# A change to a kernel

A Trainium2 kernel in Tile. Each change is traced through the code before it is run; then its result is given, and at the end why.

## The reference

~~~python
import numpy as np
def setup_inputs():
    batch, seq, dim = 16, 512, 1024
    num_loras = 8
    return {
        "x": np.random.randn(batch, seq, dim).astype(np.float32),
        "router_weights": np.random.randn(dim, num_loras).astype(np.float32),
    }
def reference(x: np.ndarray, router_weights: np.ndarray) -> np.ndarray:
    logits = np.matmul(x, router_weights)
    exp_logits = np.exp(logits - np.max(logits, axis=-1, keepdims=True))
    return (exp_logits / np.sum(exp_logits, axis=-1, keepdims=True)).astype(np.float32)
import numpy as _np_drawn
_drawn = setup_inputs
def setup_inputs():
    _np_drawn.random.seed(160462276)
    return _drawn()
~~~

## The kernel

This version passes the check below.

~~~python
from contextlib import ExitStack
import concourse.bass as bass
import concourse.tile as tile
from concourse import bass_utils, mybir
from concourse.masks import make_identity
from concourse._compat import with_exitstack
@with_exitstack
def kernel_body(
    ctx: ExitStack,
    tc: tile.TileContext,
    x: bass.AP,
    router_weights: bass.AP,
    out: bass.AP,
):
    nc = tc.nc
    P = 128
    B, S, D = x.shape
    D2, N = router_weights.shape
    assert D2 == D
    M = B * S
    KO = D // P
    J = M // P
    x_rows = x.rearrange("b s d -> (b s) d").rearrange("(p j) d -> p j d", p=P)
    out_rows = out.rearrange("b s n -> (b s) n").rearrange("(p j) n -> p j n", p=P)
    fp32 = mybir.dt.float32
    bf16 = mybir.dt.bfloat16
    Exp = mybir.ActivationFunctionType.Exp
    X = mybir.AxisListType.X
    ALU = mybir.AluOpType
    LOADS = [1, 1, 2] + [4] * 14 + [2, 1, 1]
    GROUPS = [8] * 7 + [4, 2, 1, 1]
    assert sum(LOADS) == J and sum(GROUPS) == J
    STORES = {6: (0, 56), len(GROUPS) - 1: (56, J)}
    const = ctx.enter_context(tc.tile_pool(name="const", bufs=1))
    xpool = ctx.enter_context(tc.tile_pool(name="x", bufs=1))
    xtp = ctx.enter_context(tc.tile_pool(name="xT", bufs=4))
    sm = ctx.enter_context(tc.tile_pool(name="sm", bufs=2))
    psum_t = ctx.enter_context(tc.tile_pool(name="psum_t", bufs=4, space=bass.MemoryType.PSUM))
    psum_l = ctx.enter_context(tc.tile_pool(name="psum_l", bufs=3, space=bass.MemoryType.PSUM))
    x_of = []
    with tc.manual_schedule():
        identity = const.tile([P, P], bf16)
        w_f32 = const.tile([P, KO, N], fp32)
        w_bf = const.tile([P, KO, N], bf16)
        outv = const.tile([P, J, N], fp32)
        nc.sync.dma_start(
            out=w_f32[:],
            in_=router_weights.rearrange("(ko ki) n -> ki ko n", ki=P),
        )
        j0 = 0
        for i, r in enumerate(LOADS):
            xb = xpool.tile([P, r, D], bf16, name=f"x_{i}", tag=f"x_{i}")
            nc.gpsimd.dma_start(out=xb[:], in_=x_rows[:, j0:j0 + r, :])
            x_of += [(xb, k) for k in range(r)]
            j0 += r
            if i == 0:
                make_identity(nc, identity)
        nc.vector.tensor_copy(out=w_bf[:], in_=w_f32[:])
        group_of = [(g, k) for g, n in enumerate(GROUPS) for k in range(n)]
        first = [sum(GROUPS[:g]) for g in range(len(GROUPS))]
        logits = {}
        pend = None
        def project(j, xT):
            g, k = group_of[j]
            if k == 0:
                logits[g] = psum_l.tile([P, GROUPS[g], N], fp32, name="lg")
            for ko in range(KO):
                nc.tensor.matmul(
                    logits[g][:, k, :],
                    lhsT=xT[:, ko, :],
                    rhs=w_bf[:, ko, :],
                    start=(ko == 0),
                    stop=(ko == KO - 1),
                )
            if k == GROUPS[g] - 1:
                softmax(g)
        def softmax(g):
            n, a = GROUPS[g], first[g]
            lg = logits.pop(g)
            mx = sm.tile([P, n, 1], fp32, name="mx")
            nc.vector.reduce_max(mx[:, :, 0], lg[:], axis=X)
            ex = sm.tile([P, n, N], fp32, name="ex")
            nc.vector.tensor_tensor(
                out=ex[:], in0=lg[:], in1=mx[:].broadcast_to([P, n, N]), op=ALU.subtract
            )
            ev = sm.tile([P, n, N], fp32, name="ev")
            nc.scalar.activation(ev[:], ex[:], func=Exp)
            ssum = sm.tile([P, n, 1], fp32, name="ssum")
            nc.vector.reduce_sum(ssum[:, :, 0], ev[:], axis=X)
            inv = sm.tile([P, n, 1], fp32, name="inv")
            nc.vector.reciprocal(inv[:], ssum[:])
            nc.vector.tensor_tensor(
                out=outv[:, a:a + n, :], in0=ev[:], in1=inv[:].broadcast_to([P, n, N]), op=ALU.mult
            )
            if g in STORES:
                lo, hi = STORES[g]
                nc.sync.dma_start(out=out_rows[:, lo:hi, :], in_=outv[:, lo:hi, :])
        for j in range(J):
            xb, k = x_of[j]
            pt = psum_t.tile([P, KO, P], bf16, name="pt")
            for ko in range(KO):
                nc.tensor.transpose(pt[:, ko, :], xb[:, k, ko * P:(ko + 1) * P], identity[:])
            xT = xtp.tile([P, KO, P], bf16, name="xT")
            nc.vector.tensor_copy(out=xT[:], in_=pt[:])
            if pend is not None:
                project(*pend)
            pend = (j, xT)
        project(*pend)
_INS = ['x', 'router_weights']
_OUTS = [((16, 512, 8), 'float32')]
def kernel(**inputs):
    import numpy as _np
    import concourse.bacc as _bacc
    import concourse.tile as _tile
    from concourse import mybir as _mybir
    from concourse.bass_utils import run_bass_kernel_spmd as _run
    nc = _bacc.Bacc("TRN2", target_bir_lowering=False, num_devices=1)
    arrays, args = {}, []
    for name in _INS:
        a = _np.ascontiguousarray(inputs[name])
        if a.dtype.kind in "iu":
            a = a.astype(_np.int64)
        arrays[f"in_{name}_dram"] = a
        args.append(nc.dram_tensor(f"in_{name}_dram", a.shape, _mybir.dt.from_np(a.dtype), kind="ExternalInput").ap())
    for i, (shape, dtype) in enumerate(_OUTS):
        dt = _mybir.dt.from_np(_np.dtype(dtype))
        args.append(nc.dram_tensor(f"out_{i}_dram", shape, dt, kind="ExternalOutput").ap())
    with _tile.TileContext(nc) as tc:
        kernel_body(tc, *args)
    r = _run(nc, [arrays], core_ids=[0])
    got = tuple(r.results[0][f"out_{i}_dram"] for i in range(len(_OUTS)))
    return got[0]
~~~

## The check

Each version is built for the chip and then run in the instruction-level simulator with its race detector on. The run must end, and the outputs must be finite and agree with the reference within bounds. A version can fail by a data race, a semaphore race, a deadlock, NaN or inf, wrong values, a read of memory that it has not written, or a refusal by the build. The simulator fills memory that was never written with NaN and refuses most reads of bytes that still belong to an earlier tile. Tile gives a tile its slot at its first write; tiles of one tag take their slots in the order in which the code first writes them, while other ready work may be reordered; a deadlock over slots is found when the kernel is built.

## Change 1, to the kernel above

~~~diff
--- before.py
+++ after.py
@@ -1,8 +1,8 @@
+import copy
 from contextlib import ExitStack
 import concourse.bass as bass
 import concourse.tile as tile
 from concourse import bass_utils, mybir
-from concourse.masks import make_identity
 from concourse._compat import with_exitstack
 @with_exitstack
 def kernel_body(
@@ -27,85 +27,335 @@
     Exp = mybir.ActivationFunctionType.Exp
     X = mybir.AxisListType.X
     ALU = mybir.AluOpType
-    LOADS = [1, 1, 2] + [4] * 14 + [2, 1, 1]
-    GROUPS = [8] * 7 + [4, 2, 1, 1]
-    assert sum(LOADS) == J and sum(GROUPS) == J
-    STORES = {6: (0, 56), len(GROUPS) - 1: (56, J)}
-    const = ctx.enter_context(tc.tile_pool(name="const", bufs=1))
-    xpool = ctx.enter_context(tc.tile_pool(name="x", bufs=1))
-    xtp = ctx.enter_context(tc.tile_pool(name="xT", bufs=4))
-    sm = ctx.enter_context(tc.tile_pool(name="sm", bufs=2))
-    psum_t = ctx.enter_context(tc.tile_pool(name="psum_t", bufs=4, space=bass.MemoryType.PSUM))
-    psum_l = ctx.enter_context(tc.tile_pool(name="psum_l", bufs=3, space=bass.MemoryType.PSUM))
-    x_of = []
-    with tc.manual_schedule():
-        identity = const.tile([P, P], bf16)
-        w_f32 = const.tile([P, KO, N], fp32)
-        w_bf = const.tile([P, KO, N], bf16)
-        outv = const.tile([P, J, N], fp32)
-        nc.sync.dma_start(
-            out=w_f32[:],
-            in_=router_weights.rearrange("(ko ki) n -> ki ko n", ki=P),
-        )
-        j0 = 0
+    LOADS = [4] * 13 + [2, 2, 2] + [1] * 5
+    PIECES = [4, 2, 2]
+    G = 8
+    TRIPS = 29
+    LOOP_T = 2 * TRIPS
+    ALONE = 3
+    DONE = 56
+    assert sum(LOADS) == J - 1 and sum(PIECES) == KO
+    VN, SN = 5, 3
+    place = [16640]
+    def sb(name, shape, dtype):
+        size = mybir.dt.size(dtype)
+        for n in shape[1:]:
+            size *= n
+        at = place[0]
+        place[0] = -(-(at + size) // 64) * 64
+        return nc.alloc_sbuf_tensor_at(name, shape, dtype, offset=at).ap()
+    def ps(name, shape, dtype):
+        return nc.alloc_psum_tensor(name, shape, dtype).ap()
+    with tc.tile_critical():
+        X_AT = place[0]
+        xa = sb("x_all", [P, J, D], bf16)
+        x_f32 = sb("x_f32", [P, LOADS[0], D], fp32)
+        identity = sb("identity", [P, P], bf16)
+        ident = sb("ident", [P, P], fp32)
+        w8 = sb("w8", [KO, P, N], fp32)
+        w_bf = sb("w_bf", [P, KO, N], bf16)
+        outv = sb("outv", [P, J, N], fp32)
+        filler = sb("filler", [P, 512], bf16)
+        xTv = [sb(f"xTv{i}", [P, VN, P], bf16) for i in range(2)]
+        xTs = [sb(f"xTs{i}", [P, SN, P], bf16) for i in range(2)]
+        xTz = [sb(f"xTz{i}", [P, n, P], bf16) for i, n in enumerate(PIECES)]
+        mx = [sb(f"mx{i}", [P, G, 1], fp32) for i in range(2)]
+        ex = [sb(f"ex{i}", [P, G, N], fp32) for i in range(2)]
+        ev = [sb(f"ev{i}", [P, G, N], fp32) for i in range(2)]
+        ssum = [sb(f"ssum{i}", [P, G, 1], fp32) for i in range(2)]
+        inv = [sb(f"inv{i}", [P, G, 1], fp32) for i in range(2)]
+        low = sb("low", [P, ALONE], fp32)
+        ev3 = sb("ev3", [P, ALONE, N], fp32)
+        sum3 = sb("sum3", [P, ALONE, 1], fp32)
+        inv3 = sb("inv3", [P, ALONE, 1], fp32)
+        LG_AT = 0x2000000
+        lg = ps("lg", [P, 2, G, 64], fp32)
+        ptv = [ps(f"ptv{i}", [P, 8, P], bf16) for i in range(2)]
+        pts = [ps(f"pts{i}", [P, 8, P], bf16) for i in range(2)]
+        spare = ps("spare", [P, 512], fp32)
+        extra = ps("extra", [P, 8, 64], fp32)
+        sem = tc.alloc_semaphore
+        s_f = [sem(f"s_f{i}") for i in range(2)]
+        s_w = sem("s_w")
+        s_ld = [sem(f"s_ld{i}") for i in range(len(LOADS))]
+        s_z = [sem(f"s_z{i}") for i in range(len(PIECES))]
+        s_cast = sem("s_cast")
+        s_m = sem("s_m")
+        s_d = sem("s_d")
+        s_id = sem("s_id")
+        s_idb = sem("s_idb")
+        s_fill = sem("s_fill")
+        s_wt = sem("s_wt")
+        s_wb = sem("s_wb")
+        s_xr = sem("s_xr")
+        s_tv = sem("s_tv")
+        s_ts = sem("s_ts")
+        s_cv = [sem(f"s_cv{i}") for i in range(2)]
+        s_cs = [sem(f"s_cs{i}") for i in range(2)]
+        s_zt = [sem(f"s_zt{i}") for i in range(len(PIECES))]
+        s_zc = [sem(f"s_zc{i}") for i in range(len(PIECES))]
+        s_p = sem("s_p")
+        s_ex = sem("s_ex")
+        s_ev = sem("s_ev")
+        s_low = sem("s_low")
+        s_e3 = sem("s_e3")
+        s_out = sem("s_out")
+        s_st = [sem(f"s_st{i}") for i in range(2)]
+        first = [sum(LOADS[:i]) for i in range(len(LOADS))]
+        load_of = [i for i, r in enumerate(LOADS) for _ in range(r)]
+        cols = [sum(PIECES[:i]) for i in range(len(PIECES))]
+        sp = nc.sync
+        for i in range(2):
+            sp.dma_start(
+                out=x_f32[:, 2 * i:2 * i + 2, :], in_=x_rows[:, 2 * i:2 * i + 2, :]
+            ).then_inc(s_f[i], 16)
+        for k in range(LOADS[0]):
+            sp.wait_ge(s_cast, k + 1).then_inc(s_xr, 1)
+        for i in range(1, len(LOADS)):
+            n = min(LOADS[i], LOOP_T + 1 - first[i])
+            if n > 0:
+                sp.wait_ge(s_ld[i], 16).then_inc(s_xr, n)
+        sp.wait_ge(s_z[0], 16)
+        sp.wait_ge(s_out, DONE // G)
+        sp.dma_start(out=out_rows[:, 0:DONE, :], in_=outv[:, 0:DONE, :]).then_inc(s_st[0], 16)
+        sp.wait_ge(s_out, DONE // G + 2)
+        sp.dma_start(out=out_rows[:, DONE:J, :], in_=outv[:, DONE:J, :]).then_inc(s_st[1], 16)
+        for s in s_st:
+            sp.wait_ge(s, 16)
         for i, r in enumerate(LOADS):
-            xb = xpool.tile([P, r, D], bf16, name=f"x_{i}", tag=f"x_{i}")
-            nc.gpsimd.dma_start(out=xb[:], in_=x_rows[:, j0:j0 + r, :])
-            x_of += [(xb, k) for k in range(r)]
-            j0 += r
-            if i == 0:
-                make_identity(nc, identity)
-        nc.vector.tensor_copy(out=w_bf[:], in_=w_f32[:])
-        group_of = [(g, k) for g, n in enumerate(GROUPS) for k in range(n)]
-        first = [sum(GROUPS[:g]) for g in range(len(GROUPS))]
-        logits = {}
-        pend = None
-        def project(j, xT):
-            g, k = group_of[j]
-            if k == 0:
-                logits[g] = psum_l.tile([P, GROUPS[g], N], fp32, name="lg")
-            for ko in range(KO):
-                nc.tensor.matmul(
-                    logits[g][:, k, :],
-                    lhsT=xT[:, ko, :],
-                    rhs=w_bf[:, ko, :],
-                    start=(ko == 0),
-                    stop=(ko == KO - 1),
+            if i:
+                nc.gpsimd.dma_start(
+                    out=xa[:, first[i]:first[i] + r, :], in_=x_rows[:, first[i]:first[i] + r, :]
+                ).then_inc(s_ld[i], 16)
+            if i == 2:
+                nc.gpsimd.memset(ident, 0.0).then_inc(s_m, 1)
+                nc.gpsimd.wait_ge(s_m, 1)
+                nc.gpsimd.affine_select(
+                    out=ident, in_=ident, compare_op=ALU.not_equal, fill=1.0, base=0,
+                    pattern=[[-1, P]], channel_multiplier=1,
+                ).then_inc(s_id, 1)
+                nc.gpsimd.memset(filler, 0.5).then_inc(s_fill, 1)
+        for i, n in enumerate(PIECES):
+            c = slice(cols[i] * P, (cols[i] + n) * P)
+            nc.gpsimd.dma_start(out=xa[:, J - 1, c], in_=x_rows[:, J - 1, c]).then_inc(s_z[i], 16)
+        pe = nc.tensor
+        r_x = [pe.alloc_register(f"rx{c}") for c in range(KO)]
+        r_l = pe.alloc_register("rl")
+        for c, r in enumerate(r_x):
+            pe.reg_mov(r, X_AT + D * 2 + c * P * 2 + (P - 1) * 2)
+        pe.reg_mov(r_l, LG_AT)
+        def at(ap, like, r):
+            return mybir.RegisterAccessPattern(
+                ap=ap, dtype=like.dtype, memsetref=like.tensor.name + "_set",
+                regref=r.name, is_regloc_offset=False, reg_ap_offset=r.name,
+                const_ap_offset=0, const_sub_tensor_id=0,
+            )
+        def again(like, **k):
+            return pe.add_instruction(copy.replace(like, name=f"I-{nc.next_id()}", **k))
+        def turn_ap(b, c):
+            return (ptv if c < VN else pts)[b][:, c if c < VN else c - VN, :]
+        def chunk(b, c):
+            return xTv[b][:, c, :] if c < VN else xTs[b][:, c - VN, :]
+        def loop_turn(b):
+            for c in range(KO):
+                if c == 0:
+                    pe.wait_ge(s_xr, 1).then_inc(s_xr, -1)
+                t = again(
+                    turn_like,
+                    ins=(turn_like.ins[0], at([[J * D, P], [1, P]], xa, r_x[c])),
+                    outs=(pe.lower_ap(turn_ap(b, c), opt=False),),
                 )
-            if k == GROUPS[g] - 1:
-                softmax(g)
-        def softmax(g):
-            n, a = GROUPS[g], first[g]
-            lg = logits.pop(g)
-            mx = sm.tile([P, n, 1], fp32, name="mx")
-            nc.vector.reduce_max(mx[:, :, 0], lg[:], axis=X)
-            ex = sm.tile([P, n, N], fp32, name="ex")
-            nc.vector.tensor_tensor(
-                out=ex[:], in0=lg[:], in1=mx[:].broadcast_to([P, n, N]), op=ALU.subtract
+                if c == VN - 1:
+                    t.then_inc(s_tv, 1)
+                if c == KO - 1:
+                    t.then_inc(s_ts, 1)
+            for c in range(KO):
+                pe.reg_add(r_x[c], r_x[c], D * 2)
+        def turn(j):
+            for c in range(KO):
+                t = pe.transpose(turn_ap(j % 2, c), xa[:, j, c * P:(c + 1) * P], identity)
+                if c == VN - 1:
+                    t.then_inc(s_tv, 1)
+                if c == KO - 1:
+                    t.then_inc(s_ts, 1)
+            return t
+        def multiply(b, dst):
+            for c in range(KO):
+                if c == 0:
+                    pe.wait_ge(s_cv[b], 1).then_inc(s_cv[b], -1)
+                if c == VN:
+                    pe.wait_ge(s_cs[b], 1).then_inc(s_cs[b], -1)
+                if dst is None:
+                    m = again(
+                        mult_like,
+                        ins=(
+                            pe.lower_ap(w_bf[:, c, :], opt=False),
+                            pe.lower_ap(chunk(b, c), opt=False, for_matmul_weights=True),
+                        ),
+                        outs=(at([[2 * G * 64, P], [1, N]], lg, r_l),),
+                        start_tensor_calc=(c == 0),
+                        stop_tensor_calc=(c == KO - 1),
+                    )
+                else:
+                    m = pe.matmul(
+                        dst, lhsT=chunk(b, c), rhs=w_bf[:, c, :],
+                        start=(c == 0), stop=(c == KO - 1),
+                    )
+                if c == KO - 1:
+                    m.then_inc(s_p, 1)
+            if dst is None:
+                pe.reg_add(r_l, r_l, 256)
+                pe.reg_alu(r_l, r_l, -4097, ALU.bitwise_and)
+        def fill():
+            return pe.matmul(spare, lhsT=filler[:, 0:P], rhs=filler, start=True, stop=True)
+        w_ps = extra[:, 0:N, 0:KO]
+        pe.wait_ge(s_id, 1)
+        pe.wait_ge(s_w, 16)
+        for n in range(N):
+            t = pe.transpose(w_ps[:, n, :], w8[:, :, n], ident[0:KO, 0:KO])
+        t.then_inc(s_wt, 1)
+        pe.wait_ge(s_fill, 1)
+        mult_like = fill().ins
+        pe.wait_ge(s_idb, 1)
+        pe.wait_ge(s_xr, 1).then_inc(s_xr, -1)
+        turn_like = pe.transpose(turn_ap(0, 0), xa[:, 0, 0:P], identity).ins
+        turn(0)
+        pe.wait_ge(s_wb, 1)
+        with pe.Fori(0, TRIPS):
+            loop_turn(1)
+            multiply(0, None)
+            fill()
+            loop_turn(0)
+            multiply(1, None)
+            fill()
+        def dst_of(j):
+            if j < J - ALONE:
+                return lg[:, (j // G) % 2, j % G, 0:N]
+            return (lg[:, 0, 0, 0:N], extra[:, 0, 0:N], lg[:, 1, G - 1, 0:N])[j - J + ALONE]
+        for j in range(LOOP_T, J - 2):
+            pe.wait_ge(s_ld[load_of[j + 1]], 16)
+            turn(j + 1)
+            multiply(j % 2, dst_of(j))
+        z_bank = [pts[1][:, 0:PIECES[0], :], ptv[1][:, 0:PIECES[1], :], ptv[0][:, 0:PIECES[2], :]]
+        Z_ORDER = (0, 1, 2)
+        def turn_piece(i):
+            pe.wait_ge(s_z[i], 16)
+            for c in range(PIECES[i]):
+                k = (cols[i] + c) * P
+                t = pe.transpose(z_bank[i][:, c, :], xa[:, J - 1, k:k + P], identity)
+            t.then_inc(s_zt[i], 1)
+        turn_piece(0)
+        turn_piece(1)
+        multiply((J - 2) % 2, dst_of(J - 2))
+        turn_piece(2)
+        todo = [(i, c) for i in Z_ORDER for c in range(PIECES[i])]
+        for k, (i, c) in enumerate(todo):
+            if c == 0:
+                pe.wait_ge(s_zc[i], 1)
+            m = pe.matmul(
+                dst_of(J - 1), lhsT=xTz[i][:, c, :], rhs=w_bf[:, cols[i] + c, :],
+                start=(k == 0), stop=(k == KO - 1),
             )
-            ev = sm.tile([P, n, N], fp32, name="ev")
-            nc.scalar.activation(ev[:], ex[:], func=Exp)
-            ssum = sm.tile([P, n, 1], fp32, name="ssum")
-            nc.vector.reduce_sum(ssum[:, :, 0], ev[:], axis=X)
-            inv = sm.tile([P, n, 1], fp32, name="inv")
-            nc.vector.reciprocal(inv[:], ssum[:])
-            nc.vector.tensor_tensor(
-                out=outv[:, a:a + n, :], in0=ev[:], in1=inv[:].broadcast_to([P, n, N]), op=ALU.mult
-            )
-            if g in STORES:
-                lo, hi = STORES[g]
-                nc.sync.dma_start(out=out_rows[:, lo:hi, :], in_=outv[:, lo:hi, :])
-        for j in range(J):
-            xb, k = x_of[j]
-            pt = psum_t.tile([P, KO, P], bf16, name="pt")
-            for ko in range(KO):
-                nc.tensor.transpose(pt[:, ko, :], xb[:, k, ko * P:(ko + 1) * P], identity[:])
-            xT = xtp.tile([P, KO, P], bf16, name="xT")
-            nc.vector.tensor_copy(out=xT[:], in_=pt[:])
-            if pend is not None:
-                project(*pend)
-            pend = (j, xT)
-        project(*pend)
+        m.then_inc(s_p, 1)
+        act = nc.scalar
+        act.dma_start(
+            out=w8, in_=router_weights.rearrange("(ko ki) n -> ko ki n", ko=KO)
+        ).then_inc(s_w, 16)
+        for k in range(LOADS[0]):
+            if k % 2 == 0:
+                act.wait_ge(s_f[k // 2], 16)
+            act.copy(xa[:, k, :], x_f32[:, k, :]).then_inc(s_cast, 1)
+        def power(g, n):
+            act.wait_ge(s_ex, g + 1)
+            act.activation(ev[g % 2][:, 0:n, :], ex[g % 2][:, 0:n, :], func=Exp).then_inc(s_ev, 1)
+        def power_alone(k):
+            act.wait_ge(s_low, k + 1)
+            act.activation(
+                ev3[:, k, :], dst_of(J - ALONE + k), func=Exp, bias=low[:, k:k + 1]
+            ).then_inc(s_e3, 1)
+        def act_copy(j):
+            act.wait_ge(s_ts, j + 1)
+            act.copy(xTs[j % 2], pts[j % 2][:, 0:SN, :]).then_inc(s_cs[j % 2], 1)
+        for j in range(J - 2):
+            act_copy(j)
+            if j >= G and j % G == 1:
+                power(j // G - 1, G)
+        power(DONE // G, J - ALONE - DONE)
+        power_alone(0)
+        act_copy(J - 2)
+        act.wait_ge(s_zt[0], 1)
+        act.copy(xTz[0], z_bank[0]).then_inc(s_zc[0], 1)
+        power_alone(1)
+        power_alone(2)
+        dve = nc.vector
+        dve.wait_ge(s_id, 1)
+        dve.tensor_copy(out=identity, in_=ident).then_inc(s_idb, 1)
+        dve.wait_ge(s_wt, 1)
+        dve.tensor_copy(out=w_bf, in_=w_ps.rearrange("p n ko -> p ko n")).then_inc(s_wb, 1)
+        def dve_copy(j):
+            dve.wait_ge(s_tv, j + 1)
+            dve.tensor_copy(out=xTv[j % 2], in_=ptv[j % 2][:, 0:VN, :]).then_inc(s_cv[j % 2], 1)
+        def group(g, n):
+            b = g % 2
+            rows = lg[:, b, 0:n, 0:N]
+            def peak():
+                dve.wait_ge(s_p, g * G + n)
+                dve.reduce_max(mx[b][:, 0:n, 0], rows, axis=X).then_inc(s_d, 1)
+            def diff():
+                dve.wait_ge(s_d, 3 * g + 1)
+                dve.tensor_tensor(
+                    out=ex[b][:, 0:n, :], in0=rows, in1=mx[b][:, 0:n, :].broadcast_to([P, n, N]),
+                    op=ALU.subtract,
+                ).then_inc(s_ex, 1)
+            def total():
+                dve.wait_ge(s_ev, g + 1)
+                dve.reduce_sum(ssum[b][:, 0:n, 0], ev[b][:, 0:n, :], axis=X).then_inc(s_d, 1)
+            def recip():
+                dve.wait_ge(s_d, 3 * g + 2)
+                dve.reciprocal(inv[b][:, 0:n, :], ssum[b][:, 0:n, :]).then_inc(s_d, 1)
+            def scale():
+                dve.wait_ge(s_d, 3 * g + 3)
+                dve.tensor_tensor(
+                    out=outv[:, g * G:g * G + n, :], in0=ev[b][:, 0:n, :],
+                    in1=inv[b][:, 0:n, :].broadcast_to([P, n, N]), op=ALU.mult,
+                ).then_inc(s_out, 1)
+            return [peak, diff, total, recip, scale]
+        def low_alone(k):
+            dve.wait_ge(s_p, J - ALONE + k + 1)
+            dve.reduce_max(
+                low[:, k:k + 1], dst_of(J - ALONE + k), axis=X, negate=True
+            ).then_inc(s_low, 1)
+        def dve_piece(i):
+            dve.wait_ge(s_zt[i], 1)
+            dve.tensor_copy(out=xTz[i], in_=z_bank[i]).then_inc(s_zc[i], 1)
+        later = []
+        for j in range(J - 2):
+            dve_copy(j)
+            if j >= G and j % G == 0:
+                later += group(j // G - 1, G)
+            if later:
+                later.pop(0)()
+        assert not later
+        later = group(DONE // G, J - ALONE - DONE)
+        later.pop(0)()
+        later.pop(0)()
+        low_alone(0)
+        dve_copy(J - 2)
+        later.pop(0)()
+        dve_piece(1)
+        dve_piece(2)
+        low_alone(1)
+        low_alone(2)
+        for f in later:
+            f()
+        dve.wait_ge(s_e3, ALONE)
+        dve.reduce_sum(sum3[:, :, 0], ev3, axis=X).then_inc(s_d, 1)
+        dve.wait_ge(s_d, 3 * (DONE // G + 1) + 1)
+        dve.reciprocal(inv3, sum3).then_inc(s_d, 1)
+        dve.wait_ge(s_d, 3 * (DONE // G + 1) + 2)
+        dve.tensor_tensor(
+            out=outv[:, J - ALONE:J, :], in0=ev3, in1=inv3.broadcast_to([P, ALONE, N]), op=ALU.mult
+        ).then_inc(s_out, 1)
 _INS = ['x', 'router_weights']
 _OUTS = [((16, 512, 8), 'float32')]
 def kernel(**inputs):
~~~

### Trace

**1. The diff, in order.**
- Imports: `copy` in, `make_identity` out.
- Pools and `manual_schedule` give way to one `tile_critical` with hand-placed SBUF from byte 16640 and PSUM `lg`, `ptv`, `pts`, `spare`, `extra`. Tile's waits go with them; hand semaphores replace them.
- SP: fp32 loads of rows 0-3, `s_xr` credits, two stores.
- Pool: cast loads into `xa`, `ident`, `filler`, row 63 in pieces.
- PE: weight transposes, a 29-trip loop on registers `r_x`, `r_l`, a static tail.
- ACT: `w8` load, casts, `pts` copies, exps.
- DVE: `identity`, `w_bf`, `ptv` copies, softmax.

**2. Space.** `xa` is 131072 B and ends at 147712; `x_f32` ends at 164096; everything ends near 180 KB, far below 224 KiB. PSUM: `lg` 4096 B is 2 banks, `ptv` 2, `pts` 2, `spare` 1, `extra` 1, exactly 8. `LG_AT` assumes that `lg`, allocated first, starts at the PSUM base 0x2000000; the allocator's lines are not printed.

**3. Set-up writers.** `ident`: memset, `wait_ge(s_m, 1)`, `affine_select`, `s_id`, on which PE and DVE both wait. `w8` [8,128,8] is guarded by `s_w`. Transposing `w8[:, :, n]` puts W[ko·128+p, n] in `w_ps[p, n, ko]`; the copy after `s_wt` yields `w_bf[p, ko, n]`, the old layout. `s_wb` precedes the loop, `s_fill` the first `fill()`, `s_idb` the first bf16 transpose. Cast DMAs are on Pool, and Pool touches no PSUM.

**4. Do `s_xr` credits match rows?** Casts give 4. Loads 1-12 give 48, loads 13-15 give 6, load 16 (first 58) gives min(1, 59−58) = 1, load 17 gives 0. The total is 59. PE takes one for row 0 and 58 in the loop: rows 0-58. SP grants in row order, each after `s_cast` or a full 16 on that load's own semaphore, so a passed wait for row j implies at least j+1 credits, hence row j landed. PE's decrements are not ordered against SP's later increments, yet any interleaving gives the same guarantee, since one queue makes all increments. Rows 59-62 wait on `s_ld[17..20]` directly.

**5. The address `X_AT + D*2 + c*P*2 + (P-1)*2`.** Does it read 127 elements too far with `[1, P]`? It replaces `ins[1]`, the slot that `multiply` lowers with `for_matmul_weights=True`. The Trainium skill's page "TensorE: Matmul & The Clock Gate" writes a transpose as `in.T @ identity`, so the data is the stationary operand, and it gives the fast weight load's chunk step as negative, which fits a load from the last column downward. The register then points at the last element of row 1, chunk c, and `reg_add(…, D*2)` advances a row. The lowering of a register pattern is not printed, so this is consistent but not proved.

**6. Double buffers.** PE order: turn 0; trip 0: turn 1, multiply 0, turn 2, multiply 1; trip 14: turns 29, 30, multiplies 28, 29; trip 28: turns 57, 58, multiplies 56, 57. Turn j+2 overwrites `ptv[b]` and `pts[b]` after multiply j passed `s_cv[b]` and `s_cs[b]`, which the copies raise on completion. `dve_copy(j+2)` overwrites `xTv[b]` after `s_tv ≥ j+3`, raised by a transpose issued after multiply j; the same skill page states that matmuls complete in program order. `xTs` follows by `s_ts`. Each parity semaphore moves 0, 1, 0, because its next increment needs turn j+2. In these copies DVE and ACT read different banks throughout.

**7. `lg` banks.** `r_l` steps 256 B: rows 0-7 fill bank 0, rows 8-15 bank 1, and at 4096 the mask −4097 clears bit 12. Row 57 lands in bank 1, slot 1, matching `dst_of`. `peak` of group g waits `s_p ≥ 8g+8` while PE writes the other bank. Can row 8g+16 overwrite before `diff` reads? It needs `dve_copy(8g+16)`, queued behind `total`, whose `s_ev ≥ g+1` descends from `diff`'s `s_ex`. Closed. Each `start` clears bits only, and finished rows are never added to again.

**8. Softmax chain.** `s_d` reaches 3g+1, 3g+2, 3g+3 at peak, total, recip, and each same-engine read has its wait. Group 0: `power` follows `act_copy(9)` and needs `diff`, queued after `dve_copy(9)`; both copies need only turn 9, which precedes multiply 8. No cycle forms. `power(g+2)` rewrites `ev[b]` after `s_ex ≥ g+3`, sixteen rows after `scale(g)`, with waited DVE increments between. Group 6 pops at j = 56-60, so the assert holds.

**9. Tail.** Rows 58-60 go to bank 1, slots 2-4. Row 61 goes to bank 0 behind `dve_copy(61)`, later than group 6's `total`. Row 62 goes to `extra`, free since `s_wb`. Row 63 writes bank 1: could it meet `diff` of group 7? Its first matmul waits `s_zc[0]`, raised by an ACT copy behind `power(7, 5)`, which waited `s_ex ≥ 8`. Ordered. Pieces 0 and 1 write `pts[1]`, `ptv[1]` after multiply 61 took `s_cs[1]`, `s_cv[1]`; piece 2 writes `ptv[0]` after multiply 62. `low_alone(k)` waits `s_p ≥ 62+k`, and ACT reads that bank only after `s_low ≥ k+1`, so the two readers are never in that bank at the same time. While ACT reads `extra`, DVE reads bank 1.

**10. Tail progress and counts.** `low_alone(0)` needs multiply 61, whose copies precede it. Multiply 62 needs `act_copy(62)`, behind `power_alone(0)`, which needs only `s_low ≥ 1`. `s_d`: 22 peak, 23 total, 24 recip, then 25 and 26, equal to the last two waits. `s_out` is 7 after row 55, then 8 and 9; the stores wait 7 and 9. All 64 rows of `outv` are written, and exp(logit − max) through `bias=low` with `negate=True` is the reference's term.

**11. Weighing.** No printed line gives a certain fault: counts balance, banks are kept apart, no wait cycle appears. The possible faults rest on unprinted behaviour, in this order: a refusal of the cloned instructions or register patterns at build; the unordered decrements of `s_xr` being flagged as a semaphore race; the 127-element offset being read forward, which would give wrong values or an early read of the next row. The riskiest new access is the register read of `xa` in `loop_turn`, closed by `pe.wait_ge(s_xr, 1).then_inc(s_xr, -1)`. The forecast is a pass, with moderate confidence.

Verdict before the run: it passes the check (chance of passing: 55 in 100).

### Result

The version passed the check.

## Why change 1 passed

A near version failed with a semaphore race:

~~~text
SemaphoreRace: PE (I-212) waits for semaphore $135 s_xr >= 1 but is not ordered after PE (I-183) (decremented it to 0), which can make it false again: on hardware the wait may pass before that, after it, or never.
~~~

From that version to this one:

~~~diff
--- before.py
+++ after.py
@@ -160,5 +160,5 @@
             for c in range(KO):
                 if c == 0:
-                    pe.wait_ge(s_xr, 1)
+                    pe.wait_ge(s_xr, 1).then_inc(s_xr, -1)
                 t = again(
                     turn_like,
@@ -166,6 +166,4 @@
                     outs=(pe.lower_ap(turn_ap(b, c), opt=False),),
                 )
-                if c == 0:
-                    t.then_inc(s_xr, -1)
                 if c == VN - 1:
                     t.then_inc(s_tv, 1)
@@ -185,7 +183,7 @@
             for c in range(KO):
                 if c == 0:
-                    pe.wait_ge(s_cv[b], 1)
+                    pe.wait_ge(s_cv[b], 1).then_inc(s_cv[b], -1)
                 if c == VN:
-                    pe.wait_ge(s_cs[b], 1)
+                    pe.wait_ge(s_cs[b], 1).then_inc(s_cs[b], -1)
                 if dst is None:
                     m = again(
@@ -204,8 +202,4 @@
                         start=(c == 0), stop=(c == KO - 1),
                     )
-                if c == 0:
-                    m.then_inc(s_cv[b], -1)
-                if c == VN:
-                    m.then_inc(s_cs[b], -1)
                 if c == KO - 1:
                     m.then_inc(s_p, 1)
~~~

The weakest place is the consumed credit `s_xr`. In `loop_turn`, `pe.wait_ge(s_xr, 1).then_inc(s_xr, -1)` makes one instruction test and take the credit. The next row's wait therefore cannot be met by the same credit, and the 59 credits match rows 0-58.

The near version put `t.then_inc(s_xr, -1)` on the first transpose. The Trainium skill's page "PSUM — Partial Sum Buffer" states that an update attached to an engine instruction fires at completion, while the sequencer waits only for earlier instructions to be dispatched. The message states the deciding rule and agrees with that page: a wait must be ordered after any earlier decrement that can make it false.

I-183 is likely the first transpose of `loop_turn(1)`, and I-212 the wait of `loop_turn(0)`. Between them stand 7 transposes, 8 `reg_add`, 2 waits, 8 matmuls, 2 register updates and `fill()`. These 28 instructions fit the ids. The two waits between them, on `s_cv[0]` and `s_cs[0]`, descend from turn 0, so neither orders anything after that transpose.

With `s_xr` at 1, the wait for row 2 could pass on row 1's credit. The passing run was in the simulator; a chip run is not shown.

The trace in hindsight. Step 4's count of 59 credits held, and step 11 named the deciding line. Neither asked where the decrement sits. Step 4 weighed it against SP's increments, whereas the near version's race is between PE's decrement and PE's next wait. Step 6's "0, 1, 0" left the same question unasked.

Step 8 is false in "sixteen rows after `scale(g)`". `scale(g)` follows `dve_copy(8g+12)` and `power(g+2)` follows `act_copy(8g+25)`, which is 13 rows; for g = 5 it is 52 to 61, 9 rows. The ordering through `s_ex` still holds.

Step 2 (`LG_AT`) rested on the unprinted allocator and step 5 (the 127-element offset) on unprinted lowering. The pass settles both, the build doubt and the `s_xr` doubt, for the simulator only.

To carry over. Where a hand-synchronised loop reuses a semaphore by waiting for 1 and then decrementing it, check which instruction carries the decrement. If an engine instruction carries it, it fires at completion, so find what orders that engine's next wait on the semaphore after it.
